# A change to a kernel

A Trainium2 kernel in Tile. Each change is traced through the code before it is run; then its result is given, and at the end why.

## The inputs

From the reference program:

~~~python
D_MODEL = 2048
BATCH = 1
SEQ = 256
DEPTH = 1
CHUNK = 64
D_BRANCH = D_MODEL // 2
HEAD_DIM = 64
RWKV_HEADS = D_BRANCH // HEAD_DIM
ATTN_HEADS = D_BRANCH // HEAD_DIM
LORA_DECAY = 64
LORA_ICLR = 64
DECAY_SCALE = 0.606531
PAST_CHUNKS = 8
PAST = PAST_CHUNKS * CHUNK
BAND = (PAST_CHUNKS + 1) * CHUNK
REL_CLIP = 256
N_BRANCH = 2
NORM_EPS = 1e-6
GN_EPS = 64e-5
IN_SIZES = (D_BRANCH,) * 8 + (D_MODEL,) * 2
D_IN = sum(IN_SIZES)
kernel_name = "hybrid_rwkv7_chunkattn_gated_block"
_first_inputs = setup_inputs
_narrow_inputs = setup_inputs
~~~

The reference program's inputs, by name, type and shape:

~~~text
x: float32 [1, 256, 2048]
pre_norm_g: float32 [1, 2048]
post_norm_g: float32 [1, 2048]
w_in: float32 [1, 2048, 12288]
mu_rkv: float32 [1, 3, 1024]
mu_wa: float32 [1, 2, 2048]
w0: float32 [1, 1024]
w1: float32 [1, 2048, 64]
w2: float32 [1, 64, 1024]
a0: float32 [1, 1024]
a1: float32 [1, 2048, 64]
a2: float32 [1, 64, 1024]
k_k: float32 [1, 1024]
k_a: float32 [1, 1024]
r_k: float32 [1, 16, 64]
ln_x_g: float32 [1, 1024]
ln_x_b: float32 [1, 1024]
rel_bias: float32 [1, 16, 513]
w_branch_rwkv: float32 [1, 1024, 2048]
w_branch_attn: float32 [1, 1024, 2048]
b_merge: float32 [1, 2, 2048]
w_out: float32 [1, 2048, 2048]
~~~

## The kernel

This version passes the check below.

~~~python
from collections import deque
from contextlib import ExitStack
import concourse.bass as bass
import concourse.tile as tile
from concourse import mybir
from concourse.masks import make_identity
from concourse._compat import with_exitstack
F32 = mybir.dt.float32
F32R = mybir.dt.float32r
AF = mybir.ActivationFunctionType
ALU = mybir.AluOpType
AX = mybir.AxisListType
PSUM = bass.MemoryType.PSUM
DRAM = bass.MemoryType.DRAM
QF = 2
QB = 3
PO = 1000
P = 128
D = 2048
DB = 1024
T = 256
C = 64
KT = D // P
KB = DB // P
DECAY = 0.606531
NORM_EPS = 1e-6
GN_EPS = 64e-5
V_PRE, V_MUW, V_MUA = 0, 16, 32
V_MUR, V_MUK, V_MUV = 48, 56, 64
V_A0, V_KK, V_KA, V_RK, V_LG, V_LB = 72, 80, 88, 96, 104, 112
V_BR, V_BA = 120, 136
NV = 152
O_R, O_K, O_V, O_ZR, O_Q, O_KA, O_VA, O_ZA, O_MR, O_MA = (
    0, 1024, 2048, 3072, 4096, 5120, 6144, 7168, 8192, 10240)
@with_exitstack
def kernel_body(ctx: ExitStack, tc, x, xt, vecs, w_in, wa1, w2, a2, w0, rel, w_br, w_ba, w_out, post_g, out):
    nc = tc.nc
    PE, ACT, DVE, POOL = nc.tensor, nc.scalar, nc.vector, nc.gpsimd
    cp = ctx.enter_context(tc.tile_pool(name="cp", bufs=1))
    st = ctx.enter_context(tc.tile_pool(name="st", bufs=3))
    bg = ctx.enter_context(tc.tile_pool(name="bg", bufs=1))
    tp = ctx.enter_context(tc.tile_pool(name="tp", bufs=2))
    pm = ctx.enter_context(tc.tile_pool(name="pm", bufs=3, space=PSUM))
    ps = ctx.enter_context(tc.tile_pool(name="ps", bufs=5, space=PSUM))
    dr = ctx.enter_context(tc.tile_pool(name="dr", bufs=2, space=DRAM))
    def small(name):
        return ps.tile([P, 512], F32, tag="sm", name=name)
    def col(t, o):
        return t[:, o:o + 1]
    def split(h, l, src):
        ACT.activation(h, src, AF.Copy)
        DVE.tensor_tensor(l, src, h.bitcast(F32), op=ALU.subtract)
    def w_load(src, k0, c0, nm):
        t = st.tile([P, 4, 256], F32, tag="raw", name=f"raw_{nm}", bufs=4)
        nc.sync.dma_start(t, src[k0 * P:(k0 + 4) * P, c0:c0 + 256].rearrange("(k p) c -> p k c", p=P))
        return t
    def chunks(src, ktiles, c0, nm):
        return [lambda g=g: w_load(src, g * 4, c0, f"{nm}{g}") for g in range(ktiles // 4)]
    vt = cp.tile([P, NV], F32, name="vt")
    nc.scalar.dma_start(vt, vecs)
    hth = bg.tile([P, KT, T], F32R, tag="hth", name="hth")
    htl = bg.tile([P, KT, T], F32R, tag="htl", name="htl")
    xT = [bg.tile([P, 8, T], F32, tag=t, name=f"xT_{t}") for t in ("UV", "R")]
    warm = cp.tile([P, 2], F32, name="warm")
    DVE.memset(warm, 1.0)
    ACT.activation(warm[:, 0:1], warm[:, 1:2], AF.Sqrt)
    def first_raw(g):
        def f():
            xg = xT[g // 2][:, (g % 2) * 4:(g % 2) * 4 + 4, :]
            raw = st.tile([P, 4, 256], F32, tag="raw", name=f"raw_first{g}", bufs=4)
            step = 2 if g == 0 else 4
            for k in range(0, 4, step):
                rows = slice((4 * g + k) * P, (4 * g + k + step) * P)
                nc.sync.dma_start(xg[:, k:k + step, :], xt[rows, :].rearrange("(k p) t -> p k t", p=P))
                nc.sync.dma_start(raw[:, k:k + step, :], w_in[rows, O_K:O_K + 256].rearrange("(k p) c -> p k c", p=P))
            for k in range(4):
                kk = 4 * g + k
                ACT.activation(hth[:, kk, :], xg[:, k, :], AF.Copy, scale=col(vt, V_PRE + kk))
                DVE.scalar_tensor_tensor(htl[:, kk, :], xg[:, k, :], col(vt, V_PRE + kk), hth[:, kk, :].bitcast(F32),
                                         op0=ALU.mult, op1=ALU.subtract)
            return raw
        return f
    ident = cp.tile([P, P], F32, name="ident")
    make_identity(nc, ident)
    ones = cp.tile([P, P], F32, name="ones")
    POOL.memset(ones, 1.0)
    onesb = cp.tile([P, P], F32, name="onesb")
    POOL.memset(onesb, 0.0)
    POOL.memset(onesb[0:64, 0:64], 1.0)
    POOL.memset(onesb[64:128, 64:128], 1.0)
    cen = cp.tile([P, P], F32, name="cen")
    DVE.scalar_tensor_tensor(cen, onesb, -1.0 / 64.0, ident, op0=ALU.mult, op1=ALU.add)
    eps = cp.tile([P, 3], F32, name="eps")
    POOL.memset(eps[:, 0:1], NORM_EPS)
    POOL.memset(eps[:, 1:2], GN_EPS)
    POOL.memset(eps[:, 2:3], 4.0 * NORM_EPS)
    cum = cp.tile([P, 2, 65], F32, name="cum")
    POOL.memset(cum, 1.0)
    for c in range(2):
        POOL.affine_select(cum[:, c, :], cum[:, c, :], pattern=[[1, 65]], compare_op=ALU.is_gt, fill=0.0, base=64 * c, channel_multiplier=-1)
    POOL.memset(cum[64:128, 0, :], 0.0)
    POOL.memset(cum[0:64, 1, :], 0.0)
    DVE.tensor_scalar_add(cum[0:32, 0, :], cum[0:32, 0, :], -1.0)
    DVE.tensor_scalar_add(cum[64:96, 1, :], cum[64:96, 1, :], -1.0)
    msk = cp.tile([P, 2, C], F32, name="msk")
    mtmp = tp.tile([P, 2, C], F32, tag="ta", name="mtmp")
    for m, b in ((msk, -1), (mtmp, 63)):
        POOL.memset(m, 1.0)
        POOL.affine_select(m, m, pattern=[[1, 2], [1, C]], compare_op=ALU.is_ge, fill=0.0, base=b, channel_multiplier=-1)
    DVE.tensor_copy(msk[64:128], mtmp[64:128])
    m16 = cp.tile([P, C], F32, name="m16")
    POOL.memset(m16, 0.0)
    mt2 = tp.tile([P, C], F32, tag="ta", name="mt2")
    POOL.memset(mt2, 0.0)
    for t, o in ((m16, 0), (mt2, 64)):
        for b in (0, 32):
            v = t[:, b:b + 16]
            POOL.memset(v, 1.0)
            POOL.affine_select(v, v, pattern=[[0, 16]], compare_op=ALU.is_ge, fill=0.0, base=-(o + b + 16), channel_multiplier=1)
            POOL.affine_select(v, v, pattern=[[0, 16]], compare_op=ALU.is_ge, fill=0.0, base=o + b + 31, channel_multiplier=-1)
    DVE.tensor_copy(m16[64:128], mt2[64:128])
    om = cp.tile([P, 24], F32, name="om")
    DVE.tensor_scalar(om, vt[:, V_MUR:V_MUR + 24], -1.0, 1.0, op0=ALU.mult, op1=ALU.add)
    hv = cp.tile([P, NV], F32, name="hv")
    DVE.tensor_scalar_mul(hv, vt, 0.5)
    side = deque()
    def pump(n):
        while n > 0 and side:
            try:
                next(side[0])
                n -= 1
            except StopIteration:
                side.popleft()
    def drain():
        pump(10 ** 9)
    plan = []
    def product(nm, raws, act, token_major, done=None, quota=1, before=None, load=None):
        plan.append(dict(nm=nm, raws=raws, act=act, tm=token_major, done=done, quota=quota, before=before, load=load))
    def project(nm, c0, done, token_major=False, quota=1, **kw):
        product(nm, chunks(w_in, KT, c0, nm), lambda k: (hth[:, k, :], htl[:, k, :]), token_major, done, quota, **kw)
    def matmuls(acc, q, m, kk, k, wh, wl, first, last):
        act_h, act_l = q["act"](kk)
        ms = slice(m * P, (m + 1) * P)
        if q["tm"]:
            ops = ((act_h[:, ms], wh[:, k, :]), (act_h[:, ms], wl[:, k, :]), (act_l[:, ms], wh[:, k, :]))
        else:
            ops = ((wh[:, k, ms], act_h), (wh[:, k, ms], act_l), (wl[:, k, ms], act_h))
        for n, (a, b) in enumerate(ops):
            PE.matmul(acc[:, m, :], a, b, start=first and n == 0, stop=last and n == 2)
    def run_plan():
        steps = [(q, g) for q in plan for g in range(len(q["raws"]))]
        parts = {}
        def prepare(n):
            q, g = steps[n]
            if g == 0 and q["load"]:
                q["load"]()
            raw = q["raws"][g]()
            last = q is plan[-1] and g == len(q["raws"]) - 1
            if last:
                wh = bg.tile([P, 4, 256], F32R, tag="v", name="wh_last")
                wl = bg.tile([P, 4, 256], F32R, tag="bon", name="wl_last")
            else:
                wh = st.tile([P, 4, 256], F32R, tag="wh", name=f"wh_{q['nm']}{g}")
                wl = st.tile([P, 4, 256], F32R, tag="wl", name=f"wl_{q['nm']}{g}")
            with tc.high_priority(offset=PO):
                split(wh, wl, raw)
            parts[n] = (wh, wl)
        ready = 0
        for n, (q, g) in enumerate(steps):
            while ready < len(steps) and ready <= n + 2:
                prepare(ready)
                ready += 1
            if g == 0:
                if q["before"]:
                    q["before"]()
                acc = pm.tile([P, 2, 256], F32, tag="mm", name=f"acc_{q['nm']}")
            ng = len(q["raws"])
            if q is plan[-1]:
                if g == ng - 1:
                    for m in range(2):
                        for kk in range(4 * ng):
                            matmuls(acc, q, m, kk, kk % 4, *parts[n - ng + 1 + kk // 4], kk == 0, kk == 4 * ng - 1)
                        q["done"](acc, m)
                        if m == 0:
                            acc = pm.tile([P, 2, 256], F32, tag="mm", name="acc_last")
            else:
                for m in range(2):
                    for k in range(4):
                        kk = 4 * g + k
                        matmuls(acc, q, m, kk, k, *parts[n], kk == 0 and m == 0, kk == 4 * ng - 1 and m == 1)
                pump(q["quota"])
                if g == ng - 1 and q["done"]:
                    q["done"](acc)
    rbc = cp.tile([P, T], F32, name="rbc")
    rtok = cp.tile([P, 2], F32, name="rtok")
    xtok = []
    def load_tokens():
        for i in range(2):
            t = bg.tile([P, D], F32, tag=("A", "AB0")[i], name=f"x_{i}")
            nc.sync.dma_start(t, x[i * P:(i + 1) * P, :])
            xtok.append(t)
    def norm_factor():
        pb = small("rb")
        for i in range(2):
            t = xtok[i]
            ssq = cp.tile([P, 4], F32, name=f"ssq{i}")
            for hf in range(2):
                ACT.activation(t[:, hf * 1024:(hf + 1) * 1024], t[:, hf * 1024:(hf + 1) * 1024], AF.Square, accum_out=ssq[:, hf:hf + 1])
            DVE.tensor_tensor(ssq[:, 2:3], ssq[:, 0:1], ssq[:, 1:2], op=ALU.add)
            ACT.activation(ssq[:, 3:4], ssq[:, 2:3], AF.Sqrt, scale=1.0 / D, bias=eps[:, 0:1])
            DVE.reciprocal(rtok[:, i:i + 1], ssq[:, 3:4])
            dg = tp.tile([P, P], F32, tag="ta", name=f"dg{i}")
            DVE.tensor_scalar_mul(dg, ident, rtok[:, i:i + 1])
            PE.matmul(pb[:, i * P:(i + 1) * P], ones, dg, start=True, stop=True)
        ACT.activation(rbc, pb[:, :T], AF.Copy)
    rb2 = rbc.unsqueeze(1).to_broadcast([P, 2, T])
    w2e = bg.tile([65, DB], F32, tag="w2", name="w2e")
    RA = []
    zw = cp.tile([65, T], F32, name="zw")
    za = cp.tile([P, T], F32, name="za")
    POOL.memset(zw[64:65, :], 1.0)
    def lora_raw(g):
        def f():
            wa = tp.tile([P, 4, 2, 64], F32, tag="W", name=f"lw{g}", bufs=2)
            nc.sync.dma_start(wa.rearrange("p k n c -> p k (n c)"), wa1[g * 512:(g + 1) * 512, :].rearrange("(k p) c -> p k c", p=P))
            ab = bg.tile([P, 4, 256], F32, tag=("s", "Y")[g % 2], name=f"lab{g}")
            for n, o in ((0, V_MUW), (1, V_MUA)):
                mu = vt[:, o + 4 * g:o + 4 * g + 4].unsqueeze(2).to_broadcast([P, 4, 64])
                DVE.tensor_tensor(ab[:, :, 128 + 64 * n:192 + 64 * n], wa[:, :, n, :], mu, op=ALU.mult)
            DVE.tensor_tensor(ab[:, :, 0:128].rearrange("p k (n c) -> p k n c", n=2), wa,
                              ab[:, :, 128:256].rearrange("p k (n c) -> p k n c", n=2), op=ALU.subtract)
            return ab
        return f
    def lora_done(acc):
        sh = tp.tile([P, 2, T + 1], F32, tag="xs", name="lsh", bufs=1)
        POOL.memset(sh[:, :, 0:1], 0.0)
        DVE.tensor_tensor(sh[:, :, 1:T + 1], acc, rb2, op=ALU.mult)
        t = tp.tile([P, T], F32, tag="ta", name="lz")
        DVE.tensor_tensor(t[0:64], sh[0:64, 0, 1:T + 1], sh[0:64, 1, 0:T], op=ALU.add)
        DVE.tensor_tensor(za[64:128], sh[64:128, 0, 1:T + 1], sh[64:128, 1, 0:T], op=ALU.add)
        ACT.activation(zw[0:64, :], t[0:64], AF.Tanh)
    yrh = []
    yrl = []
    G = [None, None]
    HS = (slice(0, 64), slice(64, 128))
    SB = [cp.tile([P, 4, 2, C], F32, name=f"SB{i}") for i in range(2)]
    for t in SB:
        POOL.memset(t, 0.0)
    def group_new(g):
        d = {}
        d["AB"] = [bg.tile([P, 2, 4, 4, C], F32, tag=(("AB0", "AB1"), ("yrl", "yrh"))[g][q], name=f"AB{g}{q}") for q in range(2)]
        d["A"] = bg.tile([P, 2, 4, 4, 2, C], F32, tag="A", name=f"A{g}")
        d["UV"] = bg.tile([P, 2, 4, 4, C], F32, tag="UV", name=f"UV{g}")
        for h in range(2):
            POOL.memset(d["UV"][HS[h], h], 0.0)
        d["v"] = bg.tile([P, 4, T], F32, tag="v", name=f"v{g}")
        d["bon"] = bg.tile([P, 4, T], F32, tag="bon", name=f"bon{g}")
        d["f"] = bg.tile([P, 4, 4], F32, tag="f", name=f"f{g}", bufs=2)
        d["s"] = bg.tile([P, 2, 512], F32, tag="s", name=f"s{g}")
        d["k"], d["r"] = {}, {}
        return d
    def group_decay(g):
        d = G[g]
        for i in range(2):
            p = small(f"lw{g}{i}")
            PE.matmul(p, zw[0:65, i * P:(i + 1) * P], w2e[0:65, g * 512:(g + 1) * 512], start=True, stop=True)
            ACT.activation(d["s"][:, i, :], p, AF.Tanh, scale=0.5)
            DVE.tensor_scalar(d["s"][:, i, :], d["s"][:, i, :], 0.5, 0.5, op0=ALU.mult, op1=ALU.add)
            yield
    def duo_front(j0):
        g = j0 // 4
        d = G[g]
        q0 = j0 % 4
        qs = slice(q0, q0 + 2)
        k, r = d["k"][q0], d["r"][q0]
        AB, A, v, UV = d["AB"][q0 // 2], d["A"], d["v"], d["UV"]
        def ab(n, hs=slice(0, P)):
            return AB[hs, :, :, n, :].rearrange("p j c t -> p (j c) t")
        def ch(t, hs=slice(0, P)):
            return t[hs].rearrange("p j (c t) -> p (j c) t", c=4)
        sq = tp.tile([P, 2, T], F32, tag="kk", name=f"sq{j0}")
        pn = small(f"pn{j0}")
        for m in range(2):
            ACT.activation(sq[:, m, :], k[:, m, :], AF.Square, scale=col(vt, V_KK + j0 + m))
            PE.matmul(pn[:, m * T:(m + 1) * T], onesb, sq[:, m, :], start=True, stop=True)
        rn = tp.tile([P, 2, T], F32, tag="rn", name=f"rn{j0}", bufs=1)
        ACT.activation(rn.rearrange("p m t -> p (m t)"), pn, AF.Sqrt)
        yield
        pp = tp.tile([P, 8, 65], F32, tag="pp", name=f"pp{j0}")
        iv = tp.tile([P, 8, C], F32, tag="iv", name=f"iv{j0}", bufs=1)
        ta = tp.tile([P, 2, T], F32, tag="ta", name=f"ta{j0}")
        for m in range(2):
            pc = small(f"pc{j0}{m}")
            for i in range(2):
                PE.matmul(pc[:, i * 130:(i + 1) * 130], d["s"][:, i, (q0 + m) * P:(q0 + m + 1) * P],
                          cum.rearrange("p c t -> p (c t)"), start=True, stop=True)
            pcv = pc[:, 0:260].rearrange("p (c t) -> p c t", c=4)
            ACT.activation(pp[:, 4 * m:4 * m + 4, :], pcv, AF.Exp, scale=-DECAY)
            ACT.activation(iv[:, 4 * m:4 * m + 4, :], pcv[:, :, 1:65], AF.Exp, scale=DECAY)
            pa = small(f"pa{j0}{m}")
            PE.matmul(pa[:, :T], RA[0][64:128, DB + (j0 + m) * P:DB + (j0 + m + 1) * P], za[64:128, :], start=True, stop=True)
            ACT.activation(ta[:, m, :], pa[:, :T], AF.Tanh, scale=0.5, bias=col(hv, V_A0 + j0 + m))
            yield
        for m in range(2):
            DVE.tensor_scalar_max(rn[:, m, :], rn[:, m, :], 1e-12)
            DVE.reciprocal(rn[:, m, :], rn[:, m, :])
            yield
        fr = tp.tile([P, 8], F32, tag="fr", name=f"fr{j0}")
        DVE.reciprocal(fr, pp[:, :, 0])
        frv = fr.rearrange("p (m c) -> p m c", m=2)
        ppv = pp.rearrange("p (m c) t -> p m c t", m=2)
        DVE.tensor_tensor(d["f"][:, qs, 0:3], frv[:, :, 1:4], ppv[:, :, 0:3, 64], op=ALU.mult)
        DVE.tensor_tensor(ab(1), ch(r), pp[:, :, 1:65], op=ALU.mult)
        yield
        kk = tp.tile([P, 2, T], F32, tag="kk", name=f"kk{j0}")
        for m in range(2):
            DVE.scalar_tensor_tensor(kk[:, m, :], k[:, m, :], col(vt, V_KK + j0 + m), rn[:, m, :], op0=ALU.mult, op1=ALU.mult)
        DVE.scalar_tensor_tensor(ab(0), ch(kk), -1.0, pp[:, :, 0:64], op0=ALU.mult, op1=ALU.mult)
        yield
        DVE.scalar_tensor_tensor(kk, ta, 1.0, kk, op0=ALU.add, op1=ALU.mult)
        for h in range(2):
            DVE.scalar_tensor_tensor(ab(2 + h, HS[h]), ch(kk, HS[h]), 0.5, iv[HS[h]], op0=ALU.mult, op1=ALU.mult)
        yield
        for m in range(2):
            DVE.tensor_scalar(ta[:, m, :], ta[:, m, :], 1.0, col(hv, V_KA + j0 + m), op0=ALU.subtract, op1=ALU.mult)
        DVE.scalar_tensor_tensor(k, ta, 1.0, k, op0=ALU.add, op1=ALU.mult)
        for h in range(2):
            DVE.tensor_tensor(ab(3 - h, HS[h]), ch(k, HS[h]), iv[HS[h]], op=ALU.mult)
        yield
        pb = small(f"pb{j0}")
        for m in range(2):
            DVE.scalar_tensor_tensor(r[:, m, :], r[:, m, :], col(vt, V_RK + j0 + m), k[:, m, :], op0=ALU.mult, op1=ALU.mult)
            PE.matmul(pb[:, m * T:(m + 1) * T], onesb, r[:, m, :], start=True, stop=True)
        DVE.tensor_tensor(d["bon"][:, qs, :], pb.rearrange("p (m t) -> p m t", m=2), v[:, qs, :], op=ALU.mult)
        yield
        for m in range(2):
            jj = q0 + m
            pv = small(f"pv{j0}{m}")
            for c in range(4):
                for h in range(2):
                    PE.matmul(pv[HS[1 - h], c * C:(c + 1) * C], v[:, jj, c * C:(c + 1) * C], cen[:, HS[h]], start=True, stop=True)
            ACT.activation(UV[64:128, 0, jj].rearrange("p c v -> p (c v)"), pv[64:128, 0:256], AF.Copy)
            ACT.activation(UV[0:64, 1, jj].rearrange("p c v -> p (c v)"), pv[0:64, 0:256], AF.Copy)
            yield
            pA = [small(f"pA{j0}{m}{h}") for h in range(2)]
            for c in range(4):
                for h in range(2):
                    PE.matmul(pA[h][:, c * P:(c + 1) * P], AB[HS[h], m, c, 2:4, :].rearrange("p a t -> p (a t)"),
                              AB[HS[h], m, c, 0:2, :].rearrange("p a t -> p (a t)"), start=True, stop=True)
            for h in range(2):
                DVE.tensor_tensor(A[:, h, jj], pA[h].rearrange("p (c a t) -> p c a t", c=4, a=2),
                                  msk.unsqueeze(1).to_broadcast([P, 4, 2, C]), op=ALU.mult)
            yield
    def group_back(g):
        d = G[g]
        AB, A, UV = d["AB"], d["A"], d["UV"]
        Au = A.rearrange("p h j c a t -> p h (j c) a t")
        nb = dr.tile([2, 4, 16, 16, 16], F32, tag="nb", name=f"nb{g}")
        rb = dr.tile([2, 4, 16, 16, 16], F32, tag="rb", name=f"rb{g}")
        for h in range(2):
            for b in range(4):
                p0 = 64 * h + 16 * b
                nc.scalar.dma_start(nb[h, b].rearrange("u i j -> i u j"), Au[p0:p0 + 16, h, :, 0, 16 * b:16 * b + 16])
        N = tp.tile([P, 16, 16], F32, tag="Z2", name=f"N{g}", bufs=3)
        nc.scalar.dma_start(N.rearrange("p i j -> p (i j)"), nb.rearrange("h b u i j -> (h b u) (i j)"))
        S = tp.tile([P, 16, 16], F32, tag="Z2", name=f"S{g}", bufs=3)
        pr = tp.tile([P, 256], F32, tag="kk", name=f"pr{g}")
        POOL.memset(S, 0.0)
        POOL.memset(S.rearrange("p i j -> p (i j)")[:, 0:256:17], 1.0)
        R = RA[0][:, 0:DB].rearrange("p (u t) -> p u t", u=16)
        POOL.memset(R, 0.0)
        yield
        for i in range(14, -1, -1):
            n = 15 - i
            pv = pr[:, :n * n].rearrange("p (m j) -> p m j", m=n)
            DVE.tensor_tensor(pv, S[:, i + 1:16, i + 1:16].rearrange("p j m -> p m j"),
                              N[:, i, i + 1:16].unsqueeze(1).to_broadcast([P, n, n]), op=ALU.mult)
            DVE.tensor_reduce(S[:, i, i + 1:16], pv, axis=AX.X, op=ALU.add)
            if i % 5 == 0:
                yield
        nc.scalar.dma_start(rb.rearrange("h b u i j -> (h b u) (i j)"), S.rearrange("p i j -> p (i j)"))
        for h in range(2):
            for b in range(4):
                p0 = 64 * h + 16 * b
                nc.scalar.dma_start(R[p0:p0 + 16, :, 16 * b:16 * b + 16], rb[h, b].rearrange("u i j -> i u j"))
        yield
        Rq = [R[:, q * 8:q * 8 + 8, :] for q in range(2)]
        A2, B2 = [slice(64 * h, 64 * h + 32) for h in range(2)], [slice(64 * h + 32, 64 * h + 64) for h in range(2)]
        p1, p2, p3, p4, Zt, Z2 = ([None, None] for _ in range(6))
        for q in range(2):
            Tj = tp.tile([P, 8, C], F32, tag="pp", name=f"T{g}{q}")
            DVE.transpose(Tj.rearrange("p u t -> p (u t)"), Rq[q].rearrange("p u t -> p (u t)"))
            p1[q] = small(f"z{g}{q}")
            for u in range(8):
                for h in range(2):
                    PE.matmul(p1[q][HS[h], u * C:(u + 1) * C], Au[HS[h], h, q * 8 + u, 0, :], Tj[HS[h], u, :], start=True, stop=True)
        yield
        for q in range(2):
            Zt[q] = tp.tile([P, 8, C], F32, tag="W", name=f"Z{g}{q}", bufs=2)
            DVE.tensor_tensor(Zt[q], p1[q].rearrange("p (u t) -> p u t", u=8), m16.unsqueeze(1).to_broadcast([P, 8, C]), op=ALU.mult)
            p2[q] = small(f"xx{g}{q}")
            for u in range(8):
                for h in range(2):
                    PE.matmul(p2[q][HS[h], u * C:(u + 1) * C], Zt[q][HS[h], u, :], Rq[q][HS[h], u, :], start=True, stop=True)
        yield
        for q in range(2):
            DVE.tensor_tensor(Rq[q], p2[q].rearrange("p (u t) -> p u t", u=8), Rq[q], op=ALU.add)
            T2 = tp.tile([P, 8, 32], F32, tag="Z2", name=f"T2{g}{q}", bufs=3)
            DVE.transpose(T2, Rq[q][:, :, 0:32])
            p3[q] = small(f"z2{g}{q}")
            for u in range(8):
                for h in range(2):
                    PE.matmul(p3[q][B2[h], u * 32:(u + 1) * 32], Au[A2[h], h, q * 8 + u, 0, 32:64], T2[A2[h], u, :], start=True, stop=True)
        yield
        for q in range(2):
            Z2 = tp.tile([P, 8, 32], F32, tag="Z2", name=f"Z2{g}{q}", bufs=3)
            ACT.activation(Z2[32:64].rearrange("p u t -> p (u t)"), p3[q][32:64, 0:256], AF.Copy)
            DVE.tensor_copy(Z2[96:128].rearrange("p u t -> p (u t)"), p3[q][96:128, 0:256])
            p4[q] = small(f"x2{g}{q}")
            for u in range(8):
                for h in range(2):
                    PE.matmul(p4[q][A2[h], u * 32:(u + 1) * 32], Z2[B2[h], u, :], Rq[q][B2[h], u, 32:64], start=True, stop=True)
        yield
        for q in range(2):
            ACT.activation(Rq[q][0:32, :, 32:64], p4[q][0:32, 0:256].rearrange("p (u t) -> p u t", u=8), AF.Copy)
            DVE.tensor_copy(Rq[q][64:96, :, 32:64], p4[q][64:96, 0:256].rearrange("p (u t) -> p u t", u=8))
        yield
        Y = bg.tile([P, 4, 4, C], F32, tag=("Y", "v")[g], name=f"Y{g}")
        d["Y"] = Y
        S0 = S1 = None
        for c in range(4):
            pw = small(f"pw{g}{c}")
            for jj in range(4):
                for h in range(2):
                    PE.matmul(pw[HS[h], jj * C:(jj + 1) * C], A[:, h, jj, c, 0, :], UV[:, h, jj, c, :], start=jj == 0, stop=jj == 3 and not c)
            for jj in range(4):
                for h in range(2):
                    if c:
                        PE.matmul(pw[HS[h], jj * C:(jj + 1) * C], AB[jj // 2][:, jj % 2, c, 0, :], S0[:, jj, h, :], start=False, stop=jj == 3)
            W = tp.tile([P, 4, C], F32, tag="W", name=f"W{g}{c}", bufs=2)
            ACT.activation(W.rearrange("p j t -> p (j t)"), pw[:, 0:256], AF.Copy)
            if c < 3:
                BT = tp.tile([P, 4, P], F32, tag="BT", name=f"BT{g}{c}")
                pt = small(f"pt{g}{c}")
                for jj in range(4):
                    PE.transpose(pt[:, jj * P:(jj + 1) * P], AB[jj // 2][:, jj % 2, c, 2:4, :].rearrange("p a t -> p (a t)"), ident)
                ACT.activation(BT.rearrange("p j t -> p (j t)"), pt, AF.Copy)
            pu = small(f"pu{g}{c}")
            for jj in range(4):
                for h in range(2):
                    PE.matmul(pu[HS[h], jj * C:(jj + 1) * C], R[HS[h], jj * 4 + c, :], W[HS[h], jj, :], start=True, stop=True)
            puv = pu[:, 0:256].rearrange("p (j t) -> p j t", j=4)
            DVE.tensor_copy(UV[HS[0], 0, :, c], puv[HS[0]])
            ACT.activation(UV[HS[1], 1, :, c], puv[HS[1]], AF.Copy)
            yield
            py = small(f"py{g}{c}")
            for jj in range(4):
                for h in range(2):
                    if c:
                        PE.matmul(py[HS[h], jj * C:(jj + 1) * C], S0[:, jj, h, :], AB[jj // 2][:, jj % 2, c, 1, :], start=jj == 0, stop=False)
            if c < 3:
                pg = small(f"pg{g}{c}")
                for jj in range(4):
                    for h in range(2):
                        PE.matmul(pg[HS[h], jj * C:(jj + 1) * C], BT[:, jj, HS[h]], UV[:, h, jj, c, :], start=True, stop=True)
            for jj in range(4):
                for h in range(2):
                    PE.matmul(py[HS[h], jj * C:(jj + 1) * C], UV[:, h, jj, c, :], A[:, h, jj, c, 1, :], start=jj == 0 and not c, stop=jj == 3)
            if c < 3:
                S1 = SB[c % 2]
                pgv = pg[:, 0:256].rearrange("p (j t) -> p j t", j=4)
                for h in range(2):
                    fb = d["f"][HS[h], :, c].unsqueeze(2).to_broadcast([C, 4, C])
                    src = pgv[HS[h]]
                    if c:
                        DVE.tensor_tensor(S0[HS[h], :, h, :], src, S0[HS[h], :, h, :], op=ALU.add)
                        src = S0[HS[h], :, h, :]
                    DVE.tensor_tensor(S1[HS[h], :, h, :], src, fb, op=ALU.mult)
            ACT.activation(Y[:, :, c, :], py[:, 0:256].rearrange("p (j t) -> p j t", j=4), AF.Copy)
            S0 = S1
            yield
        Yf = Y.rearrange("p j c t -> p j (c t)")
        for q in range(2):
            sq = tp.tile([P, 2, T], F32, tag="kk", name=f"ysq{g}{q}")
            ACT.activation(sq, Yf[:, 2 * q:2 * q + 2, :], AF.Square, scale=0.125)
            pvr = small(f"pvr{g}{q}")
            for m in range(2):
                PE.matmul(pvr[:, m * T:(m + 1) * T], onesb, sq[:, m, :], start=True, stop=True)
            rs = tp.tile([P, 2, T], F32, tag=("rn", "iv")[q], name=f"rs{g}{q}", bufs=1)
            ACT.activation(rs.rearrange("p m t -> p (m t)"), pvr, AF.Sqrt, bias=eps[:, 1:2])
            d[f"rs{q}"] = rs
        yield
        for q in range(2):
            for m in range(2):
                jj = 2 * q + m
                j = 4 * g + jj
                rs = d[f"rs{q}"][:, m, :]
                DVE.reciprocal(rs, rs)
                DVE.scalar_tensor_tensor(Yf[:, jj, :], Yf[:, jj, :], col(vt, V_LG + j), rs, op0=ALU.mult, op1=ALU.mult)
                yield
                DVE.scalar_tensor_tensor(Yf[:, jj, :], Yf[:, jj, :], col(vt, V_LB + j), d["bon"][:, jj, :], op0=ALU.add, op1=ALU.add)
                yield
    def rkv(j0, what):
        g = j0 // 4
        d = G[g]
        q0 = j0 % 4
        def done(acc):
            nmk = "rkv"[what]
            xs = tp.tile([P, 2, T + 1], F32, tag="xs", name=f"xs{nmk}{j0}", bufs=1)
            POOL.memset(xs[:, :, 0:1], 0.0)
            DVE.tensor_tensor(xs[:, :, 1:T + 1], acc, rb2, op=ALU.mult)
            if what == 2:
                dst = d["v"][:, q0:q0 + 2, :]
            else:
                dst = tp.tile([P, 2, T], F32, tag=nmk, name=f"{nmk}{j0}")
                d[nmk][q0] = dst
            for m in range(2):
                j = j0 + m
                ACT.activation(dst[:, m, :], xs[:, m, 1:T + 1], AF.Copy, scale=col(om, 8 * what + j))
                DVE.scalar_tensor_tensor(dst[:, m, :], xs[:, m, 0:T], col(vt, V_MUR + 8 * what + j), dst[:, m, :], op0=ALU.mult, op1=ALU.add)
            if what == 2:
                side.append(duo_front(j0))
        return done
    kept = []
    def start_rwkv():
        norm_factor()
        nc.sync.dma_start(w2e[0:64, :], w2)
        nc.sync.dma_start(w2e[64:65, :], w0)
        nc.sync.dma_start(RA[0][64:128, DB:2 * DB], a2)
    def get_RA():
        RA.append(bg.tile([P, 2 * DB], F32, tag="R", name="RA"))
        G[0] = group_new(0)
    def r0_done(acc):
        get_RA()
        start_rwkv()
        rkv(0, 1)(kept[0])
        rkv(0, 0)(acc)
    product("k0", [first_raw(q) for q in range(4)], lambda k: (hth[:, k, :], htl[:, k, :]), False, kept.append)
    project("r0", O_R, r0_done)
    project("v0", O_V, lambda acc: rkv(0, 2)(acc), load=load_tokens)
    def lora_end(acc):
        lora_done(acc)
        side.insert(0, group_decay(0))
    product("lora", [lora_raw(q) for q in range(4)], lambda k: (hth[:, k, :], htl[:, k, :]), False, lora_end, 0)
    def project_rkv(j0):
        def fresh():
            if j0 == 4:
                G[1] = group_new(1)
                side.append(group_decay(1))
        def v_done(acc):
            rkv(j0, 2)(acc)
            if j0 % 4 == 2:
                side.append(group_back(j0 // 4))
        project(f"k{j0}", O_K + j0 * P, lambda acc: rkv(j0, 1)(acc), quota=QF, before=fresh)
        project(f"r{j0}", O_R + j0 * P, lambda acc: rkv(j0, 0)(acc), quota=QF)
        project(f"v{j0}", O_V + j0 * P, v_done, quota=QF)
    def z_gate(acc, nm, tag):
        z = tp.tile([P, 2, T], F32, tag=tag, name=f"z{nm}")
        DVE.tensor_tensor(z, acc, rb2, op=ALU.mult)
        th = tp.tile([P, 2, T], F32, tag="kk", name=f"th{nm}")
        ACT.activation(th, z, AF.Tanh, scale=0.5)
        DVE.scalar_tensor_tensor(z, th, 1.0, z, op0=ALU.add, op1=ALU.mult)
        return z
    def project_zr(j0):
        def done(acc):
            z = z_gate(acc, f"r{j0}", "pp")
            y = G[j0 // 4]["Y"].rearrange("p j c t -> p j (c t)")[:, j0 % 4:j0 % 4 + 2, :]
            DVE.scalar_tensor_tensor(z, y, 0.5, z, op0=ALU.mult, op1=ALU.mult)
            split(yrh[j0 // 4][:, j0 % 4:j0 % 4 + 2, :], yrl[0][:, j0:j0 + 2, :], z)
        project(f"zr{j0}", O_ZR + j0 * P, done, quota=QB, before=drain if j0 == 4 else None)
    va = []
    def project_va(n):
        def done(acc):
            ACT.activation(va[0][:, n * 256:(n + 1) * 256], acc[:, 0, :], AF.Copy, scale=rtok[:, 0:1])
            DVE.tensor_scalar_mul(va[1][:, n * 256:(n + 1) * 256], acc[:, 1, :], rtok[:, 1:2])
        def first_va():
            t = bg.tile([P, 2, DB], F32, tag="AB0", name="va")
            va.extend((t[:, 0, :], t[:, 1, :]))
        project(f"va{n}", O_VA + n * 256, done, token_major=True, quota=QB, before=None if n else first_va)
    ya = []
    def attend(j0, q, k, z):
        E = bg.tile([P, 4, T], F32, tag=("Y", "bon")[j0 // 2 % 2], name=f"E{j0}")
        nc.scalar.dma_start(E, bass.AP(rel.tensor, 2 * j0 * 513 + 129, [[1, P], [513, 4], [1, T]]))
        POOL.memset(E[0:64, :, 0:64], -1e30)
        yield
        for m in range(2):
            j = j0 + m
            pS = [small(f"pS{j}{h}") for h in range(2)]
            for h in range(2):
                PE.matmul(pS[h][:, 0:128], q[HS[h], m, 0:128], k[HS[h], m, 0:128], start=True, stop=True)
            for h in range(2):
                PE.matmul(pS[h][:, 128:384], q[HS[h], m, 128:256], k[HS[h], m, :], start=True, stop=True)
            S = att[0][:, 2 * m:2 * m + 2, :]
            mx = tp.tile([P, 4, 3], F32, tag="mx", name=f"mx{j}")
            for h in range(2):
                DVE.tensor_tensor(S[:, h, 0:128], pS[h][:, 0:128], E[:, 2 * m + h, 0:128][:, ::-1], op=ALU.add)
                DVE.tensor_tensor(S[:, h, 128:384], pS[h][:, 128:384], E[:, 2 * m + h, :][:, ::-1], op=ALU.add)
            for n, cs in enumerate((slice(0, 128), slice(128, 384))):
                DVE.tensor_reduce(mx[:, 2 * n:2 * n + 2, 0], S[:, :, cs], axis=AX.X, op=ALU.max, negate=True)
            yield
            for n, cs in enumerate((slice(0, 128), slice(128, 384))):
                for h in range(2):
                    ACT.activation(S[:, h, cs], S[:, h, cs], AF.Exp, bias=mx[:, 2 * n + h, 0:1], accum_out=mx[:, 2 * n + h, 1:2])
            DVE.reciprocal(mx[:, :, 2], mx[:, :, 1])
            for n, cs in enumerate((slice(0, 128), slice(128, 384))):
                for h in range(2):
                    DVE.tensor_scalar_mul(S[:, h, cs], S[:, h, cs], mx[:, 2 * n + h, 2:3])
            yield
            Pt = []
            for h in range(2):
                pT = small(f"pT{j}{h}")
                for b in range(3):
                    PE.transpose(pT[:, b * P:(b + 1) * P], S[:, h, b * P:(b + 1) * P], ident)
                t = att[1][:, 2 * m + h, :]
                ACT.activation(t, pT[:, 0:384], AF.Copy)
                Pt.append(t)
            po = small(f"po{j}")
            for h in range(2):
                vc = slice((2 * j + h) * C, (2 * j + h + 1) * C)
                PE.matmul(po[HS[h], 0:256], va[0][:, vc], Pt[h][:, 0:256], start=True, stop=False)
            for h in range(2):
                vc = slice((2 * j + h) * C, (2 * j + h + 1) * C)
                PE.matmul(po[HS[h], 128:256], va[1][:, vc], Pt[h][:, 256:384], start=False, stop=True)
            yg = tp.tile([P, T], F32, tag="rn", name=f"ya{j}", bufs=1)
            DVE.scalar_tensor_tensor(yg, po[:, :T], 0.5, z[:, m, :], op0=ALU.mult, op1=ALU.mult)
            split(ya[0][:, j, :], ya[1][:, j, :], yg)
            yield
    tiles = {j0: {} for j0 in range(0, 8, 2)}
    def project_qk(j0):
        t = tiles[j0]
        def alloc():
            t["q"] = tp.tile([P, 2, T], F32, tag="k", name=f"q{j0}")
            t["k"] = tp.tile([P, 2, T], F32, tag="r", name=f"ak{j0}")
        project(f"q{j0}", O_Q + j0 * P, lambda acc: DVE.scalar_tensor_tensor(t["q"], acc, 0.125, rb2, op0=ALU.mult, op1=ALU.mult), quota=QB, before=alloc)
        project(f"ak{j0}", O_KA + j0 * P, lambda acc: DVE.tensor_tensor(t["k"], acc, rb2, op=ALU.mult), quota=QB)
    def project_za(j0):
        t = tiles[j0]
        def z_done(acc):
            later.append(attend(j0, t["q"], t["k"], z_gate(acc, f"a{j0}", "BT")))
            if ya:
                side.extend(later)
                later.clear()
        project(f"za{j0}", O_ZA + j0 * P, z_done, quota=QB)
    later = []
    att = None
    def start_att():
        nonlocal att
        drain()
        att = [bg.tile([P, 4, 384], F32, tag=t, name=f"att_{t}") for t in ("yrl", "yrh")]
        ya.extend(bg.tile([P, KB, T], F32R, tag=t, name=f"ya_{t}") for t in ("UV", "R"))
        side.extend(later)
        later.clear()
    def start_zr():
        yrh.extend(bg.tile([P, 4, T], F32R, tag=t, name=f"yrh_{t}") for t in ("w2", "s"))
        yrl.append(bg.tile([P, KB, T], F32R, tag="AB1", name="yrl"))
    project_rkv(2)
    project_rkv(4)
    project_rkv(6)
    project_qk(0)
    project_qk(2)
    for n in range(4):
        project_va(n)
    project_zr(0)
    plan[-1]["before"] = start_zr
    project_zr(2)
    project_za(0)
    project_zr(4)
    plan[-1]["before"] = start_att
    project_zr(6)
    project_za(2)
    for j0 in (4, 6):
        project_qk(j0)
        project_za(j0)
    mg = []
    def start_merge():
        drain()
        mg.append(bg.tile([P, KT, T], F32R, tag="A", name="mgh"))
        mg.extend(bg.tile([P, KB, T], F32R, tag=t, name=f"mgl_{t}") for t in ("AB0", "yrl"))
    for c in range(8):
        ts = {}
        def dm(w, o, c=c, ts=ts):
            def f(acc):
                t = tp.tile([P, 2, T], F32, tag=("W", "BT")[w], name=f"g{w}{c}", bufs=2)
                DVE.tensor_tensor(t, acc, rb2, op=ALU.mult)
                for m in range(2):
                    ACT.activation(t[:, m, :], t[:, m, :], AF.Tanh, scale=0.5, bias=col(hv, o + 2 * c + m))
                ts[w] = t
            return f
        def du(w, c=c, ts=ts):
            def f(acc):
                DVE.scalar_tensor_tensor(ts[w], ts[w], 1.0, acc, op0=ALU.add, op1=ALU.mult)
                if w:
                    DVE.tensor_tensor(ts[0], ts[0], ts[1], op=ALU.add)
                    split(mg[0][:, 2 * c:2 * c + 2, :], mg[1 + c // 4][:, 2 * (c % 4):2 * (c % 4) + 2, :], ts[0])
            return f
        project(f"mr{c}", O_MR + c * 256, dm(0, V_BR), before=None if c else start_merge)
        project(f"ma{c}", O_MA + c * 256, dm(1, V_BA))
        product(f"ur{c}", chunks(w_br, KB, c * 256, f"ur{c}"), lambda k: (yrh[k // 4][:, k % 4, :], yrl[0][:, k, :]), False, du(0))
        product(f"ua{c}", chunks(w_ba, KB, c * 256, f"ua{c}"), lambda k: (ya[0][:, k, :], ya[1][:, k, :]), False, du(1))
    fin = {}
    def start_out():
        fin["x"] = [bg.tile([P, D], F32, tag=t, name=f"xr_{t}") for t in ("yrh", "AB1")]
        fin["og"] = bg.tile([P, 2, D], F32, tag="hth", name="og")
        fin["gb"] = bg.tile([P, D], F32, tag="UV", name="gb")
        fin["so"] = cp.tile([P, 2, 8], F32, name="so")
        fin["sv"] = cp.tile([P, 2, 3], F32, name="sv")
        nc.scalar.dma_start(fin["gb"], post_g.partition_broadcast(P))
        for i in range(2):
            nc.scalar.dma_start(fin["x"][i], x[i * P:(i + 1) * P, :])
    def out_part(acc, n, i):
        cs = slice(n * 256, (n + 1) * 256)
        jk = tp.tile([P, T], F32, tag="ta", name=f"jk{n}{i}")
        ACT.activation(jk, acc[:, i, :], AF.Square, accum_out=fin["so"][:, i, n:n + 1])
        DVE.tensor_tensor(fin["og"][:, i, cs], acc[:, i, :], fin["gb"][:, cs], op=ALU.mult)
    def out_last(acc, i):
        out_part(acc, 7, i)
        sv, og, xr = fin["sv"][:, i, :], fin["og"], fin["x"][i]
        DVE.tensor_reduce(sv[:, 0:1], fin["so"][:, i, :], axis=AX.X, op=ALU.add)
        ACT.activation(sv[:, 1:2], sv[:, 0:1], AF.Sqrt, scale=1.0 / D, bias=eps[:, 2:3])
        DVE.reciprocal(sv[:, 2:3], sv[:, 1:2])
        for q in range(4):
            cs = slice(q * 512, (q + 1) * 512)
            if q == 1 and i == 1:
                ACT.activation(og[:, i, cs], og[:, i, cs], AF.Copy, scale=sv[:, 2:3])
                POOL.tensor_tensor(xr[:, cs], og[:, i, cs], xr[:, cs], op=ALU.add)
            else:
                DVE.scalar_tensor_tensor(xr[:, cs], og[:, i, cs], sv[:, 2:3], xr[:, cs], op0=ALU.mult, op1=ALU.add)
            (nc.sync, nc.scalar)[q % 2].dma_start(out[i * P:(i + 1) * P, cs], xr[:, cs])
    for n in range(8):
        def done(acc, n=n):
            for i in range(2):
                out_part(acc, n, i)
            if n == 6:
                ACT.activation(warm[:, 0:1], warm[:, 1:2], AF.Sqrt)
        product(f"o{n}", chunks(w_out, KT, n * 256, f"o{n}"), lambda k: (mg[0][:, k, :], mg[1 + k // 8][:, k % 8, :]), True, done if n < 7 else out_last,
                before=None if n else start_out)
    run_plan()
def kernel(**inputs):
    import numpy as np
    import concourse.bacc as bacc
    from concourse.bass_utils import run_bass_kernel_spmd
    a = {k: np.ascontiguousarray(v) for k, v in inputs.items()}
    def cols(v):
        return v.reshape(-1, P).T
    mu = a["mu_rkv"][0]
    vecs = np.ascontiguousarray(np.concatenate([
        cols(a["pre_norm_g"][0]), cols(a["mu_wa"][0, 0]), cols(a["mu_wa"][0, 1]),
        cols(mu[0]), cols(mu[1]), cols(mu[2]),
        cols(a["a0"][0]), cols(a["k_k"][0]), cols(a["k_a"][0]), cols(a["r_k"][0]),
        cols(a["ln_x_g"][0]), cols(a["ln_x_b"][0]),
        cols(a["b_merge"][0, 0]), cols(a["b_merge"][0, 1])], axis=1))
    arrays = {
        "x": a["x"][0], "xt": np.ascontiguousarray(a["x"][0].T), "vecs": vecs, "w_in": a["w_in"][0], "wa1": np.concatenate([a["w1"][0], a["a1"][0]], axis=1),
        "w2": a["w2"][0], "a2": a["a2"][0], "w0": a["w0"], "rel": a["rel_bias"][0],
        "w_br": a["w_branch_rwkv"][0], "w_ba": a["w_branch_attn"][0], "w_out": a["w_out"][0],
        "post_g": a["post_norm_g"][0],
    }
    nc = bacc.Bacc("TRN2", target_bir_lowering=False, num_devices=1)
    args, ins = [], {}
    for n, v in arrays.items():
        ins[n + "_d"] = v
        args.append(nc.dram_tensor(n + "_d", v.shape, F32, kind="ExternalInput").ap())
    out = nc.dram_tensor("out_d", (T, D), F32, kind="ExternalOutput").ap()
    with tile.TileContext(nc, schedule_with_timeline_sim=True) as tc:
        kernel_body(tc, *args, out)
    r = run_bass_kernel_spmd(nc, [ins], core_ids=[0])
    return r.results[0]["out_d"].reshape(1, T, D)
~~~

## The check

Each version is built for the chip and then run in the instruction-level simulator with its race detector on. The run must end, and the outputs must be finite and agree with the reference within bounds. A version can fail by a data race, a semaphore race, a deadlock, NaN or inf, wrong values, a read of memory that it has not written, or a refusal by the build. The simulator fills memory that was never written with NaN and refuses most reads of bytes that still belong to an earlier tile. Tile gives a tile its slot at its first write; tiles of one tag take their slots in the order in which the code first writes them, while other ready work may be reordered; a deadlock over slots is found when the kernel is built.

## Change 1, to the kernel above

~~~diff
--- before.py
+++ after.py
@@ -13,8 +13,10 @@
 PSUM = bass.MemoryType.PSUM
 DRAM = bass.MemoryType.DRAM
 QF = 2
-QB = 3
-PO = 1000
+QB = 2
+BQ = 2
+BD = 1
+PO = 0
 P = 128
 D = 2048
 DB = 1024
@@ -123,16 +125,24 @@
     DVE.tensor_scalar(om, vt[:, V_MUR:V_MUR + 24], -1.0, 1.0, op0=ALU.mult, op1=ALU.add)
     hv = cp.tile([P, NV], F32, name="hv")
     DVE.tensor_scalar_mul(hv, vt, 0.5)
-    side = deque()
-    def pump(n):
-        while n > 0 and side:
+    side, back = deque(), deque()
+    def step(d, n):
+        while n > 0 and d:
             try:
-                next(side[0])
+                next(d[0])
                 n -= 1
             except StopIteration:
-                side.popleft()
+                d.popleft()
+    def pump(n):
+        nonlocal turn
+        turn += 1
+        step(side, n)
+        if turn % BD == 0:
+            step(back, BQ)
     def drain():
-        pump(10 ** 9)
+        step(side, 10 ** 9)
+        step(back, 10 ** 9)
+    turn = 0
     plan = []
     def product(nm, raws, act, token_major, done=None, quota=1, before=None, load=None):
         plan.append(dict(nm=nm, raws=raws, act=act, tm=token_major, done=done, quota=quota, before=before, load=load))
@@ -351,6 +361,8 @@
                 DVE.tensor_tensor(A[:, h, jj], pA[h].rearrange("p (c a t) -> p c a t", c=4, a=2),
                                   msk.unsqueeze(1).to_broadcast([P, 4, 2, C]), op=ALU.mult)
             yield
+        if q0:
+            back.append(group_back(g))
     def group_back(g):
         d = G[g]
         AB, A, UV = d["AB"], d["A"], d["UV"]
@@ -500,6 +512,7 @@
                 yield
                 DVE.scalar_tensor_tensor(Yf[:, jj, :], Yf[:, jj, :], col(vt, V_LB + j), d["bon"][:, jj, :], op0=ALU.add, op1=ALU.add)
                 yield
+        d["ready"] = True
     def rkv(j0, what):
         g = j0 // 4
         d = G[g]
@@ -549,8 +562,6 @@
                 side.append(group_decay(1))
         def v_done(acc):
             rkv(j0, 2)(acc)
-            if j0 % 4 == 2:
-                side.append(group_back(j0 // 4))
         project(f"k{j0}", O_K + j0 * P, lambda acc: rkv(j0, 1)(acc), quota=QF, before=fresh)
         project(f"r{j0}", O_R + j0 * P, lambda acc: rkv(j0, 0)(acc), quota=QF)
         project(f"v{j0}", O_V + j0 * P, v_done, quota=QF)
@@ -563,6 +574,9 @@
         return z
     def project_zr(j0):
         def done(acc):
+            while "ready" not in G[j0 // 4]:
+                step(side, 1)
+                step(back, 1)
             z = z_gate(acc, f"r{j0}", "pp")
             y = G[j0 // 4]["Y"].rearrange("p j c t -> p j (c t)")[:, j0 % 4:j0 % 4 + 2, :]
             DVE.scalar_tensor_tensor(z, y, 0.5, z, op0=ALU.mult, op1=ALU.mult)
@@ -638,7 +652,7 @@
         def z_done(acc):
             later.append(attend(j0, t["q"], t["k"], z_gate(acc, f"a{j0}", "BT")))
             if ya:
-                side.extend(later)
+                back.extend(later)
                 later.clear()
         project(f"za{j0}", O_ZA + j0 * P, z_done, quota=QB)
     later = []
@@ -648,7 +662,7 @@
         drain()
         att = [bg.tile([P, 4, 384], F32, tag=t, name=f"att_{t}") for t in ("yrl", "yrh")]
         ya.extend(bg.tile([P, KB, T], F32R, tag=t, name=f"ya_{t}") for t in ("UV", "R"))
-        side.extend(later)
+        back.extend(later)
         later.clear()
     def start_zr():
         yrh.extend(bg.tile([P, 4, T], F32R, tag=t, name=f"yrh_{t}") for t in ("w2", "s"))
~~~

### Trace

1. The diff, hunk by hunk.
 - Constants: `QB` 3 to 2, new `BQ = 2` and `BD = 1`, `PO` 1000 to 0.
 - `side` is joined by `back`. `step(d, n)` replaces the pump loop, and `pump` steps both queues. `drain` empties `side`, then `back`.
 - `duo_front` with `q0` nonzero appends `group_back(g)` to `back` at its end. `v_done` no longer appends it.
 - `group_back` ends by setting `d["ready"]`. `project_zr` loops until it is set.
 - `attend` generators go to `back`.
 - No tile, shape, tag or operand changes. Only the code order does, and with it the first-write order in tags `sm, kk, rn, iv, pp, A, UV, bon, s, v, k, r`.

2. Names. `nonlocal turn` needs a binding in the enclosing function; `turn = 0` supplies it, and it runs before any pump. `first_raw` assigns its own local `step` inside `f`, so the outer function is not clobbered. `group_back` is defined later but looked up only when `duo_front` finishes. `q0` is 2 for j0=2 and j0=6, so each group is appended once. All names resolve.

3. `PO = 0` removes the priority boost of `split`. `wh` and `wl` have 3 slots, and `ready <= n + 2` keeps exactly parts n, n+1, n+2 live. `raw` has 4 slots. Priority changes when ready work is chosen, not dependencies or first-write order in a tag. No cycle comes from it.

4. Yield counts. `group_decay` has 2. `duo_front` has 1+2+2+1+1+1+1+1+4 = 14; `bon` is written in segment 10, UV and A in segments 11 to 14. `group_back` has 1, 3 (i=10, 5, 0), 1, then 5 up to the copy-back (10), 8 in the c loop (18), 1 (19) and 8 (27). `attend` has 7.

5. First trips. After lora, `side` = decay(0), duo(0): 16 yields, consumed over k2 and r2 (8 steps of 2). v2 finds it empty, then appends duo(2). `fresh` of k4 appends decay(1). k4 consumes duo(2) 1-8; r4 g0-g2 consume 9-14. At r4 g3 duo(2) ends, `back` receives back(0), decay(1) runs, and back(0) takes 1-2. v4 takes back(0) to 10. So all writes by `duo_front` of AB, A, UV and `f` for group 0 precede back(0) in code.

6. Does decay(1), now ahead of back(0), break tag `s`? `s0` is read only by the `pc` matmuls of duo(0) and duo(2), both already written out. The slot frees. `w2e` and `zw` are only read.

7. The middle trip is the dangerous one: duo(4) is interleaved with back(0). After v4, k6 runs duo(4) 1-8 beside back(0) 11-18. r6 g0 runs duo 9-10, then back 19-20; r6 g1 runs duo 11-12, then back 21-22; r6 g2 runs duo 13-14, then back 23-24; r6 g3 back 25-26; v6 g0 back 27 and the end.

8. Could duo(4) hold PSUM banks that back(0) needs? Tags `A` and `UV` have one slot. A1 and UV1 data are written in duo segments 11-14, at r6 g1 or later. The last reads of A0 and UV0 are in back segment 17 or 18 (c=3), at k6 g3. Those come earlier in code, so the `pv` and `pA` banks wait only on work already placed. The memset of UV1 in `group_new` waits for UV0's release, but nothing of back(0) depends on it.

9. Tag `bon` does cross. In duo segment 10, `d["bon"][:, qs, :]` of group 1 needs bon0 released, and bon0 is last read in back segment 27. So `pb4` holds one `sm` bank. What does back(0) need after that? Segment 19 takes `pvr00` and `pvr01`, the next two `sm` tiles in code; 4 of 5 banks are free. Segments 20-27 use only DVE on Y, `rs` and `bon`, without PSUM. bon0 is therefore released, then `pb4` drains. Even with banks given strictly in rotation, the two `pvr` tiles come before any reuse of `pb4`. The suspicion closes on count.

10. Single-slot tags `rn` and `iv`. rn4 is last read in duo segment 7 and iv4 in segment 9. `rs00` and `rs01` take those tags in back segment 19, placed after duo 10 at r6 g0. Neither last read depends on `bon`. duo(6) takes them again from q0 on, after back(0) ended at v6 g0. No cycle.

11. Tags with two slots. `kk`: `pr0` ends in back segment 4 before sq4 starts; kk4 is last read in duo 8, before `ysq` at 19. `pp`: T00 and T01 are used in segment 6 (v4) with `side` empty, before pp4. `W` and `BT` are not used by duo. The `p1`..`p4` banks held across yields lie in v4, with no duo between them.

12. `k` and `r`. k6 needs k2 free, and duo(2) ended at r4. q0 takes k4's slot; q2 needs k6, read by duo(6), which ends inside ak0. `v1` is written at v4's end after duo(2). Each comes in order.

13. Group 1. duo(6) takes q0 and ak0 g0-g2; back(1) starts at ak0 g3 and reaches 2, q2 brings it to 10, ak2 to 18, va0 to 26, va1 ends it. `SB` and `R` are shared with back(0), which ended at v6, so their states do not mix. Y1 in tag `v` follows v1's last reader duo(6). `va` in tag `AB0` follows back(0).

14. The `ready` loops. G[0] is ready at v6 and G[1] at va1, both before zr0, so the loops fall through. `yrl` in tag `AB1` and `yrh` in `w2` and `s` find their predecessors finished.

15. Attention. `start_att` at zr4 drains empty queues, allocates `att` and `ya`, and moves attend(0) to `back`; zr4 gives 8 steps against 7 yields. za2 appends attend(2), finished in q4 before q4's tile needs tag `k`. attend(4) finishes in q6. attend(6) is emptied by `drain` in `start_merge`, before tags `AB0` and `yrl` are retaken. E tiles alternate `Y` and `bon`: Y0 was read by zr0 and zr2, bon1 by back(1). At most two `BT` gates are live.

16. Weighing: the riskiest new access is the `bon` write of duo(4), which holds a bank while bon0 is still needed. It closes because `pvr` needs only two banks and later segments of `group_back` need none. The arithmetic and operands are unchanged, and all reads still follow their producers in code. The residual risk is a mistaken count in the interleave. The forecast is a pass.

Verdict before the run: it passes the check (chance of passing: 88 in 100).

### Result

The version passed the check.

## Why change 1 passed

A near version read memory that it had not written, or went out of bounds:

~~~text
RuntimeError: Attempt to read data for sbuf tensor A0_446 (id: 66) accessed memory that's potentially conflicting with
  - x_0_379 (line 209, id: 55)
~~~

From that version to this one:

~~~diff
--- before.py
+++ after.py
@@ -15,5 +15,5 @@
 QF = 2
 QB = 2
-BQ = 1
+BQ = 2
 BD = 1
 PO = 0
@@ -362,4 +362,6 @@
                                   msk.unsqueeze(1).to_broadcast([P, 4, 2, C]), op=ALU.mult)
             yield
+        if q0:
+            back.append(group_back(g))
     def group_back(g):
         d = G[g]
@@ -511,4 +513,5 @@
                 DVE.scalar_tensor_tensor(Yf[:, jj, :], Yf[:, jj, :], col(vt, V_LB + j), d["bon"][:, jj, :], op0=ALU.add, op1=ALU.add)
                 yield
+        d["ready"] = True
     def rkv(j0, what):
         g = j0 // 4
@@ -560,6 +563,4 @@
         def v_done(acc):
             rkv(j0, 2)(acc)
-            if j0 % 4 == 2:
-                back.append(group_back(j0 // 4))
         project(f"k{j0}", O_K + j0 * P, lambda acc: rkv(j0, 1)(acc), quota=QF, before=fresh)
         project(f"r{j0}", O_R + j0 * P, lambda acc: rkv(j0, 0)(acc), quota=QF)
@@ -574,4 +575,7 @@
     def project_zr(j0):
         def done(acc):
+            while "ready" not in G[j0 // 4]:
+                step(side, 1)
+                step(back, 1)
             z = z_gate(acc, f"r{j0}", "pp")
             y = G[j0 // 4]["Y"].rearrange("p j c t -> p j (c t)")[:, j0 % 4:j0 % 4 + 2, :]
~~~

The easiest place to break is the start of `group_back(0)`. Its first segment copies `Au[p0:p0 + 16, h, :, 0, ...]` to DRAM, over all 16 (j c) blocks of `A0`. Blocks jj 2 and 3 are written only in segments 12 and 14 of `duo_front(2)`.

Here `if q0: back.append(group_back(g))` runs after the last yield of `duo_front(2)`. That is at r4 g3, so every `A` write already stands earlier in code and Tile orders the DMA after it.

The near version appended in `v_done`, as soon as `duo_front(2)` was queued. At k4 g0 its pump gave `side` two segments and then `back` one. The DMA was traced before jj 2 and 3 of `A0` had been written. Tag `"A"` has one slot, earlier held by `x_0`, hence "Attempt to read data for sbuf tensor A0_446 ... potentially conflicting with x_0_379". The message names the tensors but not the instruction; that DMA is the likely reader.

The original kernel also appended in `v_done`, but to the same FIFO `side`, behind `duo_front`. The deciding rule is inferred from the message and the two code orders, since the check does not state it: a read is ordered only after a write already traced. The `ready` loops fall through here, because both groups finish before zr0.

On a chip. No chip run of this version is shown, and a pass in the simulator leaves that open.

The trace in hindsight. Step 5 decided it: "`back` receives back(0)" only when `duo_front(2)` ends. The recounts of 14, 27 and 7 yields, and the interleave, hold.

Step 1 lists too many tags. The order of tiles changes in `sm`, `kk`, `rn` and `iv`, but in `pp`, `A`, `UV`, `bon`, `s`, `v`, `k` and `r` the tiles are first written in the same order as before.

Step 3, "keeps exactly parts n, n+1, n+2 live", is false for the last product. Its matmuls wait for g = 3 and read four parts, n-3 to n. The fourth lies in tags `v` and `bon`, so 3 slots still suffice.

Step 6, "`s0` is read only by the `pc` matmuls", is false: `group_decay(0)` also reads it in its in-place `DVE.tensor_scalar`, earlier in code, so no harm.

Step 16 ranks the `bon` wait above the `A` read that the near version actually broke. The pass settles, for the build and simulator, the doubts over `bon` and `sm` banks and over `PO = 0`.

To carry over. When one FIFO of generators is split into two that are stepped in parallel, find the line that enqueues each consumer and count whether its producer's last tile write is already traced before the consumer's first read.
